# A change to a kernel

A Trainium2 kernel in Tile. Each change is traced through the code before it is run; then its result is given, and at the end why.

## The inputs

From the reference program:

~~~python
D_MODEL = 1024
BATCH = 1
SEQ = 1024
DEPTH = 1
PLE_DIM = 256
HG_HEADS = 4
HG_DK = 128
HG_DV = 128
HG_KW = HG_HEADS * HG_DK
HG_VW = HG_HEADS * HG_DV
HG_CHUNK = 64
FOX_HEADS = 8
FOX_DH = 64
FOX_W = FOX_HEADS * FOX_DH
FOX_BLOCK = 128
D_FF = ((-(-8 * D_MODEL // 3) + 255) // 256) * 256
EPS = 1e-6
OFF_HG_Q = 0
OFF_HG_F = OFF_HG_Q + HG_KW
OFF_HG_I = OFF_HG_F + HG_KW
OFF_HG_G = OFF_HG_I + HG_VW
OFF_FOX_Q = OFF_HG_G + HG_VW
OFF_FOX_K = OFF_FOX_Q + FOX_W
OFF_FOX_V = OFF_FOX_K + FOX_W
OFF_FOX_F = OFF_FOX_V + FOX_W
OFF_GATE = OFF_FOX_F + FOX_HEADS
IN_COLS = OFF_GATE + 2 * D_MODEL
kernel_name = "hgrn2_fox_gated_hybrid"
_drawn_inputs = setup_inputs
def setup_inputs(seed: int = 0) -> dict:
    key = jax.random.key(seed)
    ks = jax.random.split(key, 24)
    f32 = jnp.float32
    def w(k, shape, fan_in):
        return jax.random.normal(k, shape, f32) * (fan_in ** -0.5)
    def gain(k, shape):
        return 1.0 + 0.02 * jax.random.normal(k, shape, f32)
    return {
        "x": jax.random.normal(ks[0], (BATCH, SEQ, D_MODEL), f32),
        "p": jax.random.normal(ks[1], (DEPTH, BATCH, SEQ, PLE_DIM), f32),
        "norm_mix_g": gain(ks[2], (DEPTH, D_MODEL)),
        "w_in": w(ks[3], (DEPTH, D_MODEL, IN_COLS), D_MODEL),
        "hg_lb_logits": 0.1 * jax.random.normal(ks[4], (DEPTH + 1, HG_KW), f32),
        "hg_onorm_g": gain(ks[5], (DEPTH, HG_DV)),
        "fox_f_bias": jax.random.uniform(ks[6], (DEPTH, FOX_HEADS), f32, minval=1.0, maxval=4.0),
        "fox_q_norm_g": gain(ks[7], (DEPTH, FOX_DH)),
        "fox_k_norm_g": gain(ks[8], (DEPTH, FOX_DH)),
        "w_branch_a": w(ks[9], (DEPTH, HG_VW, D_MODEL), HG_VW),
        "w_branch_b": w(ks[10], (DEPTH, FOX_W, D_MODEL), FOX_W),
        "w_out": w(ks[11], (DEPTH, D_MODEL, D_MODEL), D_MODEL),
        "norm_ffn_g": gain(ks[12], (DEPTH, D_MODEL)),
        "w_ffn_gate": w(ks[13], (DEPTH, D_MODEL, D_FF), D_MODEL),
        "w_ffn_up": w(ks[14], (DEPTH, D_MODEL, D_FF), D_MODEL),
        "w_ffn_down": w(ks[15], (DEPTH, D_FF, D_MODEL), D_FF),
        "norm_ple_g": gain(ks[16], (DEPTH, D_MODEL)),
        "w_ple_gate": w(ks[17], (DEPTH, D_MODEL, D_MODEL), D_MODEL),
        "w_ple_proj": w(ks[18], (DEPTH, PLE_DIM, D_MODEL), PLE_DIM),
    }
def setup_inputs(seed=0):
    import zlib
    import numpy as np
    out = dict(_drawn_inputs(seed))
    spreads = {}
    factors = {'norm_mix_g': 5.052,
     'hg_lb_logits': 8.0,
     'hg_onorm_g': 7.57,
     'fox_q_norm_g': 8.0,
     'fox_k_norm_g': 8.0,
     'norm_ffn_g': 14.751,
     'norm_ple_g': 200.0,
     'w_ple_gate': 22.848,
     'p': 8.0,
     'w_ple_proj': 8.0}
    for name, (base, spread) in spreads.items():
        noise = np.random.default_rng([zlib.crc32(name.encode()), seed]).standard_normal(out[name].shape)
        drawn = base * np.exp(spread * noise) if base else spread * noise
        out[name] = __import__('jax').numpy.asarray(drawn.astype(out[name].dtype))
    for name, factor in factors.items():
        out[name] = (out[name] * factor).astype(out[name].dtype)
    return out
~~~

## The kernel

This version passes the check below. Parts that the changes do not touch are left out, as marked.

~~~python
import math
from contextlib import ExitStack
import numpy as np
import concourse.bass as bass
import concourse.tile as tile
from concourse import mybir
F32 = mybir.dt.float32
R = mybir.dt.float32r
U8 = mybir.dt.uint8
BF = mybir.dt.bfloat16
AF = mybir.ActivationFunctionType
ALU = mybir.AluOpType
AX = mybir.AxisListType
PSUM = bass.MemoryType.PSUM
DRAM = bass.MemoryType.DRAM
P = 128
T = 1024
D = 1024
KT = D // P
HALF = 512
D_FF = 2816
NFF = D_FF // P
HG_HEADS = 4
PAIRS = 4
EPS = 1e-6
NEG = -1.0e30
LEVELS = (64, 32, 16, 8, 4, 2, 1)
BIG = 2.0 ** 64
TINY = 2.0 ** -40
GROUP = 2
U_IN = 0
N_IN = 44
U_BR = U_IN + N_IN
U_OUT = U_BR + 8
U_GATE = U_OUT + 8
U_UP = U_GATE + NFF
U_DOWN = U_UP + NFF
U_PG = U_DOWN + NFF
U_PP = U_PG + 8
N_UNITS = U_PP + 2
C_ID, C_ONE, C_BLK, C_NH, C_SM = 0, 128, 129, 131, 163
S_MIX, S_FFN, S_PLE, S_LB, S_ON, S_GQ, S_GK, S_FB = 0, 8, 16, 24, 32, 33, 34, 35
N_SM = 36
N_CONST = C_SM + N_SM
M_DIAG, M_NAT, M_TR, N_MASK = 448, 576, 704, 832
def layer(ctx, tc, xT, pT, wts, wf_in, consts, masks, outT):
    nc = tc.nc
    dma = nc.sync.dma_start
    act = nc.scalar.activation
    tt = nc.vector.tensor_tensor
    stt = nc.vector.scalar_tensor_tensor
    ptt = nc.gpsimd.tensor_tensor
    pts = nc.gpsimd.tensor_scalar
    mm = nc.tensor.matmul
    const = ctx.enter_context(tc.tile_pool(name="const", bufs=1))
    wpool = ctx.enter_context(tc.tile_pool(name="wpool", bufs=3))
    xpool = ctx.enter_context(tc.tile_pool(name="xpool", bufs=32))
    psum = ctx.enter_context(tc.tile_pool(name="psum", bufs=2, space=PSUM))
    dram = ctx.enter_context(tc.tile_pool(name="dram", bufs=1, space=DRAM))
    def bank(tag, bufs):
        return psum.tile([P, HALF], F32, tag=tag, bufs=bufs, name=f"ps_{tag}")
    zbank = lambda: bank("z", 3)
    mbank = lambda: bank("m", 3)
    abank = lambda: bank("a", 2)
    cf = const.tile([P, N_CONST], F32, name="cf")
    cm = const.tile([P, 7 * 64 + P], U8, name="cm")
# ... lines 67 to 69 left out
    neghalf = cf[:, C_NH:C_NH + 32]
    sm = cf[:, C_SM:C_SM + N_SM]
    splits = {}
    def prep(u, pool=None, tag="w", bufs=None):
        if u in splits:
            return
        pl = pool or wpool
        raw = wpool.tile([P, D], F32, tag="raw", name="wraw")
        dma(raw, wts[u])
        hi = pl.tile([P, D], R, tag=tag + "hi", name="whi", bufs=bufs)
        lo = pl.tile([P, D], R, tag=tag + "lo", name="wlo", bufs=bufs)
        nc.scalar.copy(hi, raw)
        tt(lo, raw, hi.bitcast(F32), ALU.subtract)
        splits[u] = (hi, lo)
    order = []
    for h in range(HG_HEADS):
        order += [4 + h, h, 8 + h, 12 + h]
    for pr in range(PAIRS):
        order += [16 + pr, 20 + pr, 24 + pr]
    for j in range(8):
        order += [28 + j, 36 + j]
    order += [U_BR + j for j in range(8)] + [U_OUT + j for j in range(8)]
    for f in range(NFF):
        order += [U_GATE + f, U_UP + f]
    order += [U_PG + j for j in range(8)]
    pos = {u: i for i, u in enumerate(order)}
    def weight(u, ahead=2):
        for i in range(pos[u], min(pos[u] + ahead + 1, len(order))):
            prep(order[i])
        return splits.pop(u)
    def mm3(ps, w, x, k, first, last):
        mm(ps, w[0], x[0], start=first, stop=False)
        mm(ps, w[0], x[1], start=False, stop=False)
        mm(ps, w[1], x[0], start=False, stop=last)
    def project(u, xs, banks):
        hi, lo = weight(u)
        for h in range(2):
            n = len(xs[h])
            for k in range(n):
                s = slice(k * P, (k + 1) * P)
                mm3(banks[h], (hi[:, s], lo[:, s]), xs[h][k], k, k == 0, k == n - 1)
    def split_scaled(src, gain, h):
        hi = xpool.tile([P, HALF], R, tag="x", name="xhi")
        lo = xpool.tile([P, HALF], R, tag="x", name="xlo")
        act(hi, src, AF.Copy if gain is None else AF.Identity,
            scale=1.0 if gain is None else gain)
        if gain is None:
            tt(lo, src, hi.bitcast(F32), ALU.subtract)
        else:
            stt(lo, src, gain, hi.bitcast(F32), ALU.mult, ALU.subtract)
        return hi, lo
    def broadcast_rows(r8, h, ps):
        for q in range(4):
            c = h * 4 + q
            nc.tensor.transpose(ps[:, q * P:(q + 1) * P],
                                r8[:, c:c + 1].broadcast_to([P, P]), ident)
    def rms_stats(acc):
        ps = mbank()
        for b in range(8):
            mm(ps[:, b:b + 1], acc[:, b * P:(b + 1) * P], ones1, start=True, stop=True)
        nat = const.tile([P, 8], F32, tag="nat", name="nat")
        r8 = const.tile([P, 8], F32, tag="r8", name="r8")
        nc.vector.tensor_scalar(nat, ps[:, 0:8], 1.0 / D, EPS, ALU.mult, ALU.add)
        ptt(r8, nat, neghalf[:, 0:8], ALU.pow)
        return r8
    def rms_spread(r8):
        rb = const.tile([P, T], F32, tag="rb", name="rb")
        for h in range(2):
            pr = mbank()
            broadcast_rows(r8, h, pr)
            nc.scalar.copy(rb[:, h * HALF:(h + 1) * HALF], pr)
        return rb
    hv = lambda t, h: t[:, h * HALF:(h + 1) * HALF]
    order_pe = tc.manual_schedule(engines={mybir.EngineType.PE})
    order_pe.__enter__()
    zstack = ExitStack()
    zpool = zstack.enter_context(tc.tile_pool(name="zpool", bufs=4, side="right"))
    dma(cf, consts)
    hstack = ExitStack()
    hg = hstack.enter_context(tc.tile_pool(name="hg", bufs=2, side="right"))
    page = lambda tag, bufs=None: hg.tile([P, T], F32, tag=tag, bufs=bufs, name=tag)
    w2 = lambda: hg.tile([P, HALF], F32, tag="w2", bufs=4, name="w2")
    def halves(t):
        return [hv(t, 0), hv(t, 1)]
    hT = [[], []]
    acc = const.tile([P, T], F32, tag="rb", name="acc")
    first = [[zbank(), zbank()], [zbank(), abank()]]
    prep(order[0])
    for k in range(KT):
        xr = zpool.tile([P, T], F32, tag="z", name="xr") if k < 4 else page("GV"[k // 6])
        dma(xr, xT[k * P:(k + 1) * P, :])
        if k < 2:
            prep(order[k + 1])
        for h in range(2):
            hT[h].append(split_scaled(hv(xr, h), sm[:, S_MIX + k:S_MIX + k + 1], h))
        for i in range(2):
            hi, lo = splits[order[i]]
            ks = slice(k * P, (k + 1) * P)
            for h in range(2):
                mm3(first[i][h], (hi[:, ks], lo[:, ks]), hT[h][k], k, k == 0, k == KT - 1)
        act(xr if k else acc, xr, AF.Square)
        if k:
            (ptt if k % 2 else tt)(acc, acc, xr, ALU.add)
    for i in range(2):
        splits.pop(order[i])
    mf = zpool.tile([P, T], F32, tag="z", name="mf")
    dma(mf[:, 0:N_MASK], masks)
    nc.vector.tensor_copy(cm, mf[:, 0:M_NAT])
    identb = const.tile([P, P], BF, name="identb")
    nc.vector.tensor_copy(identb, ident)
    mnat = const.tile([P, P], BF, name="mnat")
    nc.vector.tensor_copy(mnat, mf[:, M_NAT:M_NAT + P])
    mtr = const.tile([P, P], BF, name="mtr")
    nc.vector.tensor_copy(mtr, mf[:, M_TR:M_TR + P])
    lb = const.tile([P, 4], F32, name="lb")
    oml = const.tile([P, 4], F32, name="oml")
    le = const.tile([P, 8], F32, name="le")
    lm = const.tile([P, 4], F32, name="lm")
# ... lines 188 to 196 left out
    gq8 = const.tile([P, 1], F32, name="gq8")
    nc.vector.tensor_scalar(gq8, sm[:, S_GQ:S_GQ + 1], 0.125, None, ALU.mult)
    def zproj(u, dst=None):
        hi, lo = weight(u)
        if dst is None:
            z = zpool.tile([P, T], F32, tag="z", name="z")
            dst = [hv(z, 0), hv(z, 1)]
        else:
            z = None
        for h in range(2):
            ps = zbank()
            for k in range(KT):
                s = slice(k * P, (k + 1) * P)
                mm3(ps, (hi[:, s], lo[:, s]), hT[h][k], k, k == 0, k == KT - 1)
                run_deferred()
                if k == KT - 1:
                    tt(dst[h], ps, hv(rb, h), ALU.mult)
                yield
        return z
# ... lines 216 to 218 left out
    def defer(n, fn):
        deferred.append([n, fn])
    def run_deferred():
        for d in deferred:
            d[0] -= 1
        while deferred and deferred[0][0] <= 0:
            deferred.pop(0)[1]()
    def fill(n):
        debt[0] += n
        while debt[0] >= 1 and stream:
            debt[0] -= 1
            if next(stream[0], stream) is stream:
                stream.pop(0)
    def drain():
        debt[0] = 0.0
        while stream:
            fill(1)
        while deferred:
            deferred.pop(0)[1]()
        debt[0] = 0.0
    ya = dram.tile([HALF, T], F32, name="ya")
    yb = dram.tile([HALF, T], F32, name="yb")
    S = hg.tile([P, 8, P], F32, tag="S", bufs=1, name="S")
    Kf = [hg.tile([P, T], F32, tag=f"Kt{i}", bufs=1, name="Kt") for i in range(2)]
# ... lines 243 to 245 left out
    def hg_project(h, out):
        Fp, Qp = page("F"), page("Q")
        if h:
            yield from zproj(4 + h, halves(Fp))
            for i, _ in enumerate(zproj(h, halves(Qp))):
                if i == 2 * KT - 1:
                    out.append([Fp, Qp, None, None, page("b")])
                yield
            zv = yield from zproj(8 + h)
        else:
            out.append([Fp, Qp, None, None, page("b")])
            zv = zpool.tile([P, T], F32, tag="z", name="z")
            for i, t in enumerate((Fp, Qp)):
                for g in range(2):
                    tt(hv(t, g), first[i][g], hv(rb, g), ALU.mult)
            for g in range(2):
                tt(hv(zv, g), third[g], hv(rb, g), ALU.mult)
        Gp = page("G")
        Vp = page("V").rearrange("p (a b) -> p a b", b=P)
        out[h][2:4] = Vp, Gp
        def turn_v(g):
            ps = mbank()
            for q in range(4):
                c = g * 4 + q
                nc.tensor.transpose(ps[:, q * P:(q + 1) * P], zv[:, c * P:(c + 1) * P], ident)
            nc.scalar.copy(Vp[:, g * 4:g * 4 + 4, :].rearrange("p a b -> p (a b)"), ps)
        defer(4, lambda: turn_v(0))
        defer(7, lambda: turn_v(1))
        yield from zproj(12 + h, halves(Gp))
    def hg_decay(h, Fp, Qp, Vp, Gp, b):
        act(Fp, Fp, AF.Sigmoid)
        t = zpool.tile([P, T], F32, tag="z", name="t")
        act(t, Qp, AF.Sigmoid)
        nc.vector.tensor_scalar(Fp, Fp, oml[:, h:h + 1], lb[:, h:h + 1], ALU.mult, ALU.add)
        M = zpool.tile([P, T], F32, tag="z", name="M")
# ... lines 281 to 289 left out
    def hg_gain(Gp):
        t = zpool.tile([P, T], F32, tag="z", name="t")
        act(t, Gp, AF.Sigmoid)
        stt(Gp, Gp, sm[:, S_ON:S_ON + 1], t, ALU.mult, ALU.mult)
    def hg_mix(h, Fp, Qp, Vp, Gp, b):
        K = page("K", 1)
        pts(K, Fp, -1.0, 1.0, ALU.mult, ALU.add)
        for li, hf in enumerate(LEVELS):
# ... lines 298 to 301 left out
            Qt = hg.tile([P, HALF], F32, tag="Qt", name="Qt")
# ... lines 303 to 340 left out
        E = page("w4", 3)
# ... lines 342 to 360 left out
        KH = hg.tile([P, 8, P], F32, tag="w4", bufs=3, name="KH")
# ... lines 362 to 369 left out
        el = const.tile([P, 8], F32, tag="el", name="el")
# ... lines 371 to 374 left out
        for g in range(2):
# ... lines 376 to 381 left out
            for q in range(n):
                c = g * 4 + q
                s = hg.tile([P, P], F32, tag="st", bufs=8, name="st")
# ... lines 385 to 389 left out
        nat = const.tile([P, 8], F32, tag="nat", name="nat")
        r8 = const.tile([P, 8], F32, tag="r8", name="r8")
# ... lines 392 to 422 left out
    def fox_project(pr, i):
        z = yield from zproj(16 + 4 * i + pr)
        raws[pr].append(z)
    crow = dram.tile([16, T], F32, name="crow")
    def fox_gates():
# ... lines 428 to 432 left out
        nc.scalar.copy(wfs[:, :, 0:8], wfv)
        tt(wfs[:, :, 32:40], wfv, wfs[:, :, 0:8].bitcast(F32), ALU.subtract)
        c1 = page("Q")[0:8]
        c2 = page("F")[0:8]
        for h in range(2):
            ps = zbank()
            for k in range(KT):
                for i in range(2):
                    mm(ps[0:40], wfs[:, k, :], hT[h][k][i], start=(k == 0 and i == 0),
                       stop=(k == KT - 1 and i == 1))
                yield
            nc.vector.tensor_copy(hv(c1, h), ps[32:40])
            tt(hv(c1, h), ps[0:8], hv(c1, h), ALU.add)
        tt(c1, c1, rb[0:8], ALU.mult)
        nc.vector.tensor_scalar(c1, c1, sm[0:8, S_FB:S_FB + 1], None, ALU.add)
        stt(c2, c1, -1.0, c1, ALU.mult, ALU.max)
        act(c2, c2, AF.Exp, scale=-1.0)
        act(c2, c2, AF.Ln, bias=1.0)
        nc.vector.tensor_scalar(c1, c1, 0.0, -1.0, ALU.min, ALU.mult)
        tt(c1, c1, c2, ALU.add)
        one8 = cf[0:8, C_ONE:C_ONE + 1].broadcast_to([8, T])
        nc.vector.tensor_tensor_scan(c2, one8, c1, 0.0, ALU.mult, ALU.add)
        chi = page("G")[0:8].bitcast(R)
        clo = c1.bitcast(R)
        nc.scalar.copy(chi, c2)
        tt(clo, c2, chi.bitcast(F32), ALU.subtract)
        dma(crow[0:8], chi.bitcast(F32))
        dma(crow[8:16], clo.bitcast(F32))
    third = [abank(), mbank()]
    hi, lo = weight(order[2])
    for h in range(2):
        for k in range(KT):
            ks = slice(k * P, (k + 1) * P)
            mm3(third[h], (hi[:, ks], lo[:, ks]), hT[h][k], k, k == 0, k == KT - 1)
        if h == 0:
            r8 = rms_stats(acc)
    rb = rms_spread(r8)
    heads = []
    stream.append(hg_project(0, heads))
    drain()
    hg_decay(0, *heads[0])
    for h in range(HG_HEADS):
        if h + 1 < HG_HEADS:
            stream.append(hg_project(h + 1, heads))
        else:
            stream.append(fox_gates())
            for i in range(3):
                stream.append(fox_project(0, i))
        hg_mix(h, *heads[h])
        drain()
    hstack.close()
    fstack = ExitStack()
    fx = fstack.enter_context(tc.tile_pool(name="fx", bufs=2, side="right", reuse_waits="tile"))
    f2 = lambda dt=F32: fx.tile([P, HALF], dt, tag="w2", bufs=4, name="w2")
    fb = lambda t: t.bitcast(F32)
    QA = [fx.tile([P, T], R, tag=f"QA{i}", bufs=1, name="QA") for i in range(2)]
    KA = [fx.tile([P, T], R, tag=f"KA{i}", bufs=1, name="KA") for i in range(2)]
    QB = [fx.tile([P, T], R, tag=f"QB{i}", bufs=1, name="QB") for i in range(2)]
    KB = [fx.tile([P, T], R, tag=f"KB{i}", bufs=1, name="KB") for i in range(2)]
    VH = fx.tile([P, 8, 192], R, tag="VH", bufs=1, name="VH")
    VL = fx.tile([P, 8, 192], R, tag="VL", bufs=1, name="VL")
# ... lines 494 to 499 left out
    def fox_stats(pr, i):
        z = raws[pr][i]
        pst = mbank()
        for h in range(2):
            sq = f2()
# ... lines 505 to 508 left out
        nat = const.tile([P, 16], F32, tag="nat16", name="nat16")
        r16 = const.tile([P, 16], F32, tag="r16", name="r16")
        nc.vector.tensor_scalar(nat, pst[:, 0:16], 1.0 / 64, EPS, ALU.mult, ALU.add)
        ptt(r16, nat, neghalf[:, 0:16], ALU.pow)
        rx = fx.tile([P, 16, 64], F32, tag="rx", bufs=1, name="rx")
        nc.vector.tensor_copy(rx, r16.unsqueeze(2).broadcast_to([P, 16, 64]))
        staged[pr, i] = rx
    def fox_norm(pr, i):
        z = raws[pr][i]
        rx = staged[pr, i]
        hi = fx.tile([P, T], R, tag="stg", bufs=2, name="hi")
        lo = z.bitcast(R)
        gain = gq8 if i == 0 else sm[:, S_GK:S_GK + 1]
# ... lines 522 to 561 left out
    def fox_mix(pr, steps, before):
# ... lines 563 to 565 left out
        u = const.tile([P, 16], F32, tag="u", name="u")
        u2 = const.tile([P, 8], F32, tag="u2", name="u2")
# ... lines 568 to 588 left out
        uh = const.tile([16, P], R, tag="uh", name="uh")
        ul = const.tile([16, P], R, tag="ul", name="ul")
# ... lines 591 to 596 left out
        LAG = 3
        count = 0
        late = []
        for h in range(2):
# ... lines 601 to 603 left out
            def weigh():
                i, a, off, n, ph, pl = pend.pop(0)
                vs = slice(a * 64, a * 64 + P)
                mm(av[a][:, off:], VH[:, i, vs], ph[:, 0:n], start=i == 0, stop=False)
                mm(av[a][:, off:], VH[:, i, vs], pl[:, 0:n], start=False, stop=False)
                mm(av[a][:, off:], VL[:, i, vs], ph[:, 0:n], start=False, stop=i == nblk - 1)
            for i in range(nblk):
# ... lines 611 to 614 left out
                for a in range(2):
# ... lines 616 to 621 left out
                    p = fx.tile([P, HALF], F32, tag="p", bufs=2, name="p")
                    ph = fx.tile([P, HALF], R, tag="ph", bufs=3, name="ph")
                    pl = fx.tile([P, HALF], R, tag="pl", bufs=3, name="pl")
                    act(p[:, 0:n], ps[:, 0:n], AF.Exp)
                    pts(ph[:, 0:n], p[:, 0:n], 1.0, 0.0, ALU.mult, ALU.add)
                    tt(pl[:, 0:n], p[:, 0:n], fb(ph[:, 0:n]), ALU.subtract)
                    pend.append((i, a, t0 - h * HALF, n, ph, pl))
                    fill(0.75)
                    if len(pend) >= LAG:
                        weigh()
                    count += 1
                    if count in steps:
                        steps[count]()
                    if late and count % 2:
                        late.pop(0)()
            while pend:
                weigh()
# ... lines 639 to 642 left out
            nc.vector.tensor_copy(den[64:128], av[1][0:64])
            nc.scalar.copy(y[0:64], av[0][0:64])
            nc.scalar.copy(y[64:128], av[1][64:128])
            def divide(q, h=h, den=den, y=y):
                s = slice(q * P, (q + 1) * P)
                nc.vector.reciprocal(den[:, s], den[:, s])
                tt(y[:, s], y[:, s], den[:, s], ALU.mult)
                if q == 3:
                    dma(yb[pr * P:(pr + 1) * P, h * HALF:(h + 1) * HALF], y)
            late += [lambda q=q, f=divide: f(q) for q in range(4)]
        return late
    gates = {}
    gorder = [(j, ab) for j in range(8) for ab in range(2)]
    def gate_project(j, ab, pool):
        if pool is zpool:
            t = yield from zproj(28 + ab * 8 + j)
            gates[j, ab] = [hv(t, 0), hv(t, 1)]
        else:
            t = [pool.tile([P, HALF], F32, tag="g", bufs=32, name="g") for _ in range(2)]
            yield from zproj(28 + ab * 8 + j, t)
            gates[j, ab] = t
    NZ = 3
    stream.append(fox_project(1, 0))
    fox_stats(0, 0)
    fill(4)
# ... lines 668 to 674 left out
    for pr in range(PAIRS):
        steps = {}
        if pr + 1 < PAIRS:
            for i in range(1 if pr == 0 else 0, 3):
                stream.append(fox_project(pr + 1, i))
            nx = pr + 1
            steps = {12: lambda: fox_stats(nx, 0), 15: lambda: fox_norm(nx, 0),
                     18: lambda: fox_stats(nx, 1), 21: lambda: fox_norm(nx, 1)}
        else:
            for j, ab in gorder[:NZ]:
                stream.append(gate_project(j, ab, zpool))
        late = fox_mix(pr, steps, late)
        drain()
    for f in late:
        f()
    fstack.close()
    gstack = ExitStack()
    gp = gstack.enter_context(tc.tile_pool(name="gp", bufs=32, reuse_waits="tile"))
    tstack = ExitStack()
    tp = tstack.enter_context(tc.tile_pool(name="tp", bufs=2, side="right", reuse_waits="tile"))
    for j, ab in gorder[NZ:]:
        stream.append(gate_project(j, ab, gp))
    drain()
    order_pe.__exit__(None, None, None)
    yT = [[], []]
    for k in range(8):
        src = ya if k < 4 else yb
        kk = k % 4
        t = tp.tile([P, T], F32, tag="y", bufs=2, name="y")
        dma(t, src[kk * P:(kk + 1) * P, :])
        for h in range(2):
            yT[h].append(split_scaled(hv(t, h), None, h))
    mT = [[], []]
    for j in range(8):
        hi, lo = weight(U_BR + j)
        for h in range(2):
            b2 = [zbank(), zbank()]
            for ab in range(2):
                for k in range(4):
                    kk = ab * 4 + k
                    s = slice(kk * P, (kk + 1) * P)
                    mm3(b2[ab], (hi[:, s], lo[:, s]), yT[h][kk], k, k == 0, k == 3)
            ga, gb = gates[j, 0][h], gates[j, 1][h]
            act(ga, ga, AF.Sigmoid)
            act(gb, gb, AF.Sigmoid)
            t1 = tp.tile([P, HALF], F32, tag="t1", name="t1")
            t2 = tp.tile([P, HALF], F32, tag="t2", name="t2")
            tt(t1, b2[0], ga, ALU.mult)
            tt(t2, b2[1], gb, ALU.mult)
            ptt(t1, t1, t2, ALU.add)
            mh = gp.tile([P, HALF], R, tag="g", bufs=32, name="mh")
            ml = gp.tile([P, HALF], R, tag="g", bufs=32, name="ml")
            nc.scalar.copy(mh, t1)
            tt(ml, t1, mh.bitcast(F32), ALU.subtract)
            mT[h].append((mh, ml))
    tstack.close()
    zstack.close()
    x1p = ctx.enter_context(tc.tile_pool(name="x1p", bufs=8, side="right"))
    x1 = []
    fT = [[], []]
    squares = [None]
    def residual_norm(j, h, t, g0, xs, acc):
        xs[h].append(split_scaled(t, sm[:, g0 + j:g0 + j + 1], h))
        if j == 0:
            act(hv(acc, h), t, AF.Square)
        else:
            if h == 0:
                squares[0] = wpool.tile([P, T], F32, tag="raw", name="sq")
            sq = hv(squares[0], h)
            act(sq, t, AF.Square)
            ptt(hv(acc, h), hv(acc, h), sq, ALU.add)
    acc = const.tile([P, T], F32, tag="rb", name="acc")
    for j in range(8):
        t = x1p.tile([P, T], F32, tag="x1", name="x1")
        dma(t, xT[j * P:(j + 1) * P, :])
        banks = [zbank(), zbank()]
        project(U_OUT + j, mT, banks)
        for h in range(2):
            tt(hv(t, h), banks[h], hv(t, h), ALU.add)
            residual_norm(j, h, hv(t, h), S_FFN, fT, acc)
        x1.append(t)
    gstack.close()
    rb = rms_spread(rms_stats(acc))
    astack = ExitStack()
    ap = astack.enter_context(tc.tile_pool(name="ap", bufs=2))
    groups = [list(range(g, min(g + GROUP, NFF))) for g in range(0, NFF, GROUP)]
    hp = [[], []]
    acc2 = None
    def ffn_up(f):
        bg = [zbank(), zbank()]
        project(U_GATE + f, fT, bg)
        s = []
        for h in range(2):
            t = ap.tile([P, HALF], F32, tag="s", bufs=4, name="s")
            tt(t, bg[h], hv(rb, h), ALU.mult)
            act(t, t, AF.Silu)
            ptt(t, t, hv(rb, h), ALU.mult)
            s.append(t)
        bu = [zbank(), zbank()]
        project(U_UP + f, fT, bu)
        out = []
        for h in range(2):
            tt(s[h], bu[h], s[h], ALU.mult)
            ah = ap.tile([P, HALF], R, tag="ah", bufs=3 * GROUP, name="ah")
            al = ap.tile([P, HALF], R, tag="al", bufs=3 * GROUP, name="al")
            nc.scalar.copy(ah, s[h])
            tt(al, s[h], ah.bitcast(F32), ALU.subtract)
            out.append((ah, al))
        return out
    def ffn_down(grp, acts, last):
        nonlocal acc2
        for f in grp:
            prep(U_DOWN + f, ap, "d", 4)
        ws = [splits.pop(U_DOWN + f) for f in grp]
        if last:
            acc2 = const.tile([P, T], F32, tag="rb", name="acc")
        for j in range(8):
            s = slice(j * P, (j + 1) * P)
            for h in range(2):
                ps = mbank() if (j + h) % 2 else abank()
                for i in range(len(grp)):
                    mm3(ps, (ws[i][0][:, s], ws[i][1][:, s]), acts[i][h], i, i == 0,
                        i == len(grp) - 1)
                t = hv(x1[j], h)
                tt(t, ps, t, ALU.add)
                if last:
                    residual_norm(j, h, t, S_PLE, hp, acc2)
    prev = None
    for grp in groups:
        acts = [ffn_up(grp[0])]
        if prev is not None:
            ffn_down(*prev, False)
        acts += [ffn_up(f) for f in grp[1:]]
        prev = (grp, acts)
    for i in range(2):
        prep(U_PG + i)
    ffn_down(*prev, True)
    pT2 = [[], []]
    wp = []
    for k in range(2):
        t = wpool.tile([P, T], F32, tag="raw", name="pr")
        dma(t, pT[k * P:(k + 1) * P, :])
        for h in range(2):
            a = ap.tile([P, HALF], F32, tag="s", bufs=4, name="pa").bitcast(R)
            b = ap.tile([P, HALF], R, tag="al" if h else "ah", bufs=3 * GROUP, name="pb")
            nc.scalar.copy(a, hv(t, h))
            tt(b, hv(t, h), a.bitcast(F32), ALU.subtract)
            pT2[h].append((a, b))
        prep(U_PP + k, ap, "d", 4)
        wp.append(splits.pop(U_PP + k))
    def ple_project(j):
        bp = [mbank(), abank()]
        s = slice(j * P, (j + 1) * P)
        for h in range(2):
            for k in range(2):
                mm3(bp[h], (wp[k][0][:, s], wp[k][1][:, s]), pT2[h][k], k, k == 0, k == 1)
        return bp
    for j in range(8):
        bg = [zbank(), zbank()]
        project(U_PG + j, hp, bg)
        bp = ple_project(j)
        if j == 0:
            rb2 = rms_spread(rms_stats(acc2))
        for h in range(2):
            t = ap.tile([P, HALF], F32, tag="al" if h else "ah", bufs=3 * GROUP, name="o")
            tt(t, bg[h], hv(rb2, h), ALU.mult)
            act(t, t, AF.Sigmoid)
            tt(t, bp[h], t, ALU.mult)
            tt(t, t, hv(x1[j], h), ALU.add)
            dma(outT[j * P:(j + 1) * P, h * HALF:(h + 1) * HALF], t)
    astack.close()
def _tiles(w):
    k, n = w.shape
    return w.reshape(k // P, P, n // P, P).transpose(2, 1, 0, 3).reshape(n // P, P, k)
def _constants():
    c = np.zeros((P, C_SM), np.float32)
# ... lines 851 to 856 left out
    m = np.zeros((P, N_MASK), np.float32)
    for li, hf in enumerate(LEVELS):
        col = np.arange(64)
        m[:, li * 64:(li + 1) * 64] = (i[:, None] // (2 * hf) == col[None, :] // hf) & (i[:, None] % (2 * hf) < hf)
    m[:, M_DIAG:M_DIAG + P] = np.eye(P)
    m[:, M_NAT:M_NAT + P] = np.where(i[None, :] > i[:, None], NEG, 0.0)
    m[:, M_TR:M_TR + P] = np.where(i[:, None] > i[None, :], NEG, 0.0)
    return c, m
def kernel(**inputs):
    import concourse.bacc as _bacc
    from concourse.bass_utils import run_bass_kernel_spmd as _run
    a = {k: np.asarray(v) for k, v in inputs.items()}
    col = lambda v: v.reshape(-1, P).T
    w_in = a["w_in"][0]
    big = np.concatenate([w_in[:, 0:3584], w_in[:, 3592:]], axis=1)
    br = np.concatenate([a["w_branch_a"][0], a["w_branch_b"][0]], axis=0)
    units = np.concatenate(
        [_tiles(big), _tiles(br), _tiles(a["w_out"][0]), _tiles(a["w_ffn_gate"][0]),
         _tiles(a["w_ffn_up"][0]), a["w_ffn_down"][0].reshape(NFF, P, D),
         _tiles(a["w_ple_gate"][0]), a["w_ple_proj"][0].reshape(2, P, D)], axis=0)
    wf = w_in[:, 3584:3592].reshape(KT, P, 8).transpose(1, 0, 2).reshape(P, 64)
    c, m = _constants()
    sm = np.zeros((P, N_SM), np.float32)
# ... lines 880 to 894 left out
    args = [nc.dram_tensor(k, v.shape, mybir.dt.from_np(v.dtype), kind="ExternalInput").ap()
            for k, v in arrays.items()]
    args.append(nc.dram_tensor("outT", (D, T), F32, kind="ExternalOutput").ap())
# ... lines 898 to 902 left out
~~~

## The check

Each version is built for the chip and then run in the instruction-level simulator with its race detector on. The run must end, and the outputs must be finite and agree with the reference within bounds. A version can fail by a data race, a semaphore race, a deadlock, NaN or inf, wrong values, a read of memory that it has not written, or a refusal by the build. The simulator fills memory that was never written with NaN and refuses most reads of bytes that still belong to an earlier tile. Tile gives a tile its slot at its first write; tiles of one tag take their slots in the order in which the code first writes them, while other ready work may be reordered; a deadlock over slots is found when the kernel is built.

## Change 1, to the kernel above

~~~diff
--- before.py
+++ after.py
@@ -27,7 +27,6 @@
 LEVELS = (64, 32, 16, 8, 4, 2, 1)
 BIG = 2.0 ** 64
 TINY = 2.0 ** -40
-GROUP = 2
 U_IN = 0
 N_IN = 44
 U_BR = U_IN + N_IN
@@ -53,8 +52,8 @@
     pts = nc.gpsimd.tensor_scalar
     mm = nc.tensor.matmul
     const = ctx.enter_context(tc.tile_pool(name="const", bufs=1))
+    xpool = ctx.enter_context(tc.tile_pool(name="xpool", bufs=32))
     wpool = ctx.enter_context(tc.tile_pool(name="wpool", bufs=3))
-    xpool = ctx.enter_context(tc.tile_pool(name="xpool", bufs=32))
     psum = ctx.enter_context(tc.tile_pool(name="psum", bufs=2, space=PSUM))
     dram = ctx.enter_context(tc.tile_pool(name="dram", bufs=1, space=DRAM))
     def bank(tag, bufs):
@@ -74,7 +73,7 @@
         if u in splits:
             return
         pl = pool or wpool
-        raw = wpool.tile([P, D], F32, tag="raw", name="wraw")
+        raw = wpool.tile([P, D], F32, tag="raw", bufs=2, name="wraw")
         dma(raw, wts[u])
         hi = pl.tile([P, D], R, tag=tag + "hi", name="whi", bufs=bufs)
         lo = pl.tile([P, D], R, tag=tag + "lo", name="wlo", bufs=bufs)
@@ -89,13 +88,12 @@
     for j in range(8):
         order += [28 + j, 36 + j]
     order += [U_BR + j for j in range(8)] + [U_OUT + j for j in range(8)]
-    for f in range(NFF):
-        order += [U_GATE + f, U_UP + f]
     order += [U_PG + j for j in range(8)]
     pos = {u: i for i, u in enumerate(order)}
     def weight(u, ahead=2):
         for i in range(pos[u], min(pos[u] + ahead + 1, len(order))):
-            prep(order[i])
+            if (order[i] < U_GATE) == (u < U_GATE):
+                prep(order[i])
         return splits.pop(u)
     def mm3(ps, w, x, k, first, last):
         mm(ps, w[0], x[0], start=first, stop=False)
@@ -123,8 +121,8 @@
             c = h * 4 + q
             nc.tensor.transpose(ps[:, q * P:(q + 1) * P],
                                 r8[:, c:c + 1].broadcast_to([P, P]), ident)
-    def rms_stats(acc):
-        ps = mbank()
+    def rms_stats(acc, bank):
+        ps = bank()
         for b in range(8):
             mm(ps[:, b:b + 1], acc[:, b * P:(b + 1) * P], ones1, start=True, stop=True)
         nat = const.tile([P, 8], F32, tag="nat", name="nat")
@@ -132,10 +130,10 @@
         nc.vector.tensor_scalar(nat, ps[:, 0:8], 1.0 / D, EPS, ALU.mult, ALU.add)
         ptt(r8, nat, neghalf[:, 0:8], ALU.pow)
         return r8
-    def rms_spread(r8):
+    def rms_spread(r8, bank):
         rb = const.tile([P, T], F32, tag="rb", name="rb")
         for h in range(2):
-            pr = mbank()
+            pr = bank()
             broadcast_rows(r8, h, pr)
             nc.scalar.copy(rb[:, h * HALF:(h + 1) * HALF], pr)
         return rb
@@ -465,8 +463,8 @@
             ks = slice(k * P, (k + 1) * P)
             mm3(third[h], (hi[:, ks], lo[:, ks]), hT[h][k], k, k == 0, k == KT - 1)
         if h == 0:
-            r8 = rms_stats(acc)
-    rb = rms_spread(r8)
+            r8 = rms_stats(acc, mbank)
+    rb = rms_spread(r8, mbank)
     heads = []
     stream.append(hg_project(0, heads))
     drain()
@@ -658,7 +656,7 @@
             t = yield from zproj(28 + ab * 8 + j)
             gates[j, ab] = [hv(t, 0), hv(t, 1)]
         else:
-            t = [pool.tile([P, HALF], F32, tag="g", bufs=32, name="g") for _ in range(2)]
+            t = [pool.tile([P, HALF], F32, tag=f"g{h}", name="g") for h in range(2)]
             yield from zproj(28 + ab * 8 + j, t)
             gates[j, ab] = t
     NZ = 3
@@ -689,7 +687,7 @@
         f()
     fstack.close()
     gstack = ExitStack()
-    gp = gstack.enter_context(tc.tile_pool(name="gp", bufs=32, reuse_waits="tile"))
+    gp = gstack.enter_context(tc.tile_pool(name="gp", bufs=16, reuse_waits="tile"))
     tstack = ExitStack()
     tp = tstack.enter_context(tc.tile_pool(name="tp", bufs=2, side="right", reuse_waits="tile"))
     for j, ab in gorder[NZ:]:
@@ -722,106 +720,230 @@
             tt(t1, b2[0], ga, ALU.mult)
             tt(t2, b2[1], gb, ALU.mult)
             ptt(t1, t1, t2, ALU.add)
-            mh = gp.tile([P, HALF], R, tag="g", bufs=32, name="mh")
-            ml = gp.tile([P, HALF], R, tag="g", bufs=32, name="ml")
+            mh = gp.tile([P, HALF], R, tag=f"g{h}", name="mh")
+            ml = gp.tile([P, HALF], R, tag=f"g{h}", name="ml")
             nc.scalar.copy(mh, t1)
             tt(ml, t1, mh.bitcast(F32), ALU.subtract)
             mT[h].append((mh, ml))
     tstack.close()
     zstack.close()
-    x1p = ctx.enter_context(tc.tile_pool(name="x1p", bufs=8, side="right"))
+    x1d = dram.tile([D, T], F32, name="x1d")
+    qstack = ExitStack()
+    xq = qstack.enter_context(tc.tile_pool(name="xq", bufs=10, side="right", reuse_waits="tile"))
+    ostack = ExitStack()
+    op = ostack.enter_context(tc.tile_pool(name="op", bufs=3, side="right", reuse_waits="tile"))
+    slots = []
+    def xslot():
+        n = len(slots)
+        if n < 32:
+            t = xpool.tile([P, HALF], R, tag="x", name="xo")
+        elif n < 42:
+            t = xq.tile([P, HALF], R, tag="x", name="xo")
+        else:
+            t = xb.tile([P, HALF], R, tag="x", name="xo")
+        slots.append(t)
+        return t
+    def split_to(src, gain, hi, lo):
+        if gain is None:
+            nc.scalar.copy(hi, src)
+            tt(lo, src, hi.bitcast(F32), ALU.subtract)
+        else:
+            act(hi, src, AF.Identity, scale=gain)
+            stt(lo, src, gain, hi.bitcast(F32), ALU.mult, ALU.subtract)
+        return hi, lo
+    fB = {n: [None] * 4 for n in ("b11", "b21", "b22", "t1", "t2", "t3", "t4")}
+    w5 = lambda: op.tile([P, HALF], F32, tag="w5", bufs=3, name="w5")
+    def out_project(j):
+        t = op.tile([P, T], F32, tag="x1", bufs=3, name="x1")
+        dma(t, xT[j * P:(j + 1) * P, :])
+        banks = [zbank(), zbank()]
+        project(U_OUT + j, mT, banks)
+        for h in range(2):
+            tt(hv(t, h), banks[h], hv(t, h), ALU.add)
+            if j == 0:
+                act(hv(acc, h), hv(t, h), AF.Square)
+            else:
+                sq = w5()
+                act(sq, hv(t, h), AF.Square)
+                ptt(hv(acc, h), hv(acc, h), sq, ALU.add)
+        dma(x1d[j * P:(j + 1) * P, :], t)
+        return t
+    def operand(n, k, src, gain):
+        fB[n][k] = split_to(src, gain, xslot(), xslot())
+    def operands_upper(k, xa):
+        ga = sm[:, S_FFN + k:S_FFN + k + 1]
+        operand("b11", k, hv(xa, 0), ga)
+        d = w5()
+        tt(d, hv(xa, 1), hv(xa, 0), ALU.subtract)
+        operand("t1", k, d, ga)
+        nc.vector.tensor_scalar(d, d, ga, None, ALU.mult)
+        return d
+    def operands_lower(k, xa, xc, d):
+        ga = sm[:, S_FFN + k:S_FFN + k + 1]
+        gc = sm[:, S_FFN + k + 4:S_FFN + k + 5]
+        operand("b21", k, hv(xc, 0), gc)
+        operand("b22", k, hv(xc, 1), gc)
+        stt(d, hv(xc, 1), gc, d, ALU.mult, ALU.subtract)
+        operand("t2", k, d, None)
+        e = w5()
+        nc.vector.tensor_scalar(e, hv(xa, 1), ga, None, ALU.mult)
+        stt(e, hv(xc, 1), gc, e, ALU.mult, ALU.subtract)
+        operand("t3", k, e, None)
+        stt(d, hv(xc, 0), gc, d, ALU.mult, ALU.subtract)
+        operand("t4", k, d, None)
+    acc = const.tile([P, T], F32, tag="rb", name="acc")
+    for k in range(3):
+        xa = out_project(k)
+        d = operands_upper(k, xa)
+        xc = out_project(k + 4)
+        operands_lower(k, xa, xc, d)
+    xa = out_project(3)
+    xc = out_project(7)
+    gstack.close()
+    bstack = ExitStack()
+    xb = bstack.enter_context(tc.tile_pool(name="xb", bufs=14, reuse_waits="tile"))
+    d = operands_upper(3, xa)
+    order_pe = tc.manual_schedule(engines={mybir.EngineType.PE})
+    order_pe.__enter__()
+    astack = ExitStack()
+    ap = astack.enter_context(tc.tile_pool(name="ap", bufs=2, reuse_waits="tile"))
+    hid = dram.tile([D_FF, T], F32, name="hid")
+    w6 = lambda: bp.tile([P, HALF], F32, tag="w6", name="w6")
+    w7 = lambda: ap.tile([P, HALF], F32, tag="w7", bufs=4, name="w7")
+    def ffn_weights(f):
+        rp = wpool if f % 2 == 0 else ap
+        rg = rp.tile([P, D], F32, tag="raw", bufs=2, name="rg")
+        dma(rg, wts[U_GATE + f])
+        ru = rp.tile([P, D], F32, tag="raw", bufs=2, name="ru")
+        dma(ru, wts[U_UP + f])
+        g = split_to(rg, None, wpool.tile([P, D], R, tag="whi", name="ghi"),
+                     wpool.tile([P, D], R, tag="wlo", name="glo"))
+        u = split_to(hv(ru, 1), None, hv(wpool.tile([P, D], R, tag="whi", name="uhi"), 0),
+                     hv(wpool.tile([P, D], R, tag="wlo", name="ulo"), 0))
+        ptt(hv(ru, 1), hv(ru, 0), hv(ru, 1), ALU.add)
+        ptt(hv(ru, 0), hv(rg, 0), hv(ru, 0), ALU.subtract)
+        tt(hv(rg, 0), hv(ru, 1), hv(rg, 0), ALU.subtract)
+        tt(hv(rg, 1), hv(rg, 1), hv(rg, 0), ALU.subtract)
+        a = split_to(ru, None, ap.tile([P, D], R, tag="shi", name="sahi"),
+                     ap.tile([P, D], R, tag="slo", name="salo"))
+        b = split_to(rg, None, ap.tile([P, D], R, tag="shi", name="sbhi"),
+                     ap.tile([P, D], R, tag="slo", name="sblo"))
+        return {"a11": (g, 0), "a12": (g, 1), "a22": (u, 0), "s3": (a, 0), "s1": (a, 1),
+                "s2": (b, 0), "s4": (b, 1)}
+    def block(n, w, x):
+        (hi, lo), half = w
+        ps = (zbank, mbank)[n % 2]()
+        for k in range(4):
+            s = slice(half * HALF + k * P, half * HALF + (k + 1) * P)
+            mm3(ps, (hi[:, s], lo[:, s]), x[k], k, k == 0, k == 3)
+        return ps
+    wnext = ffn_weights(0)
+    operands_lower(3, xa, xc, d)
+    ostack.close()
+    bp = astack.enter_context(tc.tile_pool(name="bp", bufs=8, reuse_waits="tile"))
+    for f in range(NFF):
+        w = wnext
+        p1, p5 = w7(), w7()
+        nc.scalar.copy(p1, block(f, w["a11"], fB["b11"]))
+        q5 = block(f + 1, w["s1"], fB["t1"])
+        nc.scalar.copy(p5, q5)
+        c11, u2, u4 = w6(), w6(), w6()
+        tt(c11, block(f, w["a12"], fB["b21"]), p1, ALU.add)
+        if f == 0:
+            r8 = rms_stats(acc, abank)
+        tt(u2, block(f + 1, w["s2"], fB["t2"]), p1, ALU.add)
+        if f == 0:
+            rb = rms_spread(r8, abank)
+        tt(u4, q5, u2, ALU.add)
+        tt(c11, c11, hv(rb, 0), ALU.mult)
+        if f + 1 < NFF:
+            wnext = ffn_weights(f + 1)
+        tt(u4, block(f, w["s4"], fB["b22"]), u4, ALU.add)
+        tt(u4, u4, hv(rb, 1), ALU.mult)
+        tt(u2, block(f + 1, w["s3"], fB["t3"]), u2, ALU.add)
+        ptt(p5, u2, p5, ALU.add)
+        for s, h in ((c11, 0), (u4, 1)):
+            act(s, s, AF.Silu)
+            ptt(s, s, hv(rb, h), ALU.mult)
+        tt(u2, block(f, w["a22"], fB["t4"]), u2, ALU.add)
+        tt(c11, c11, u2, ALU.mult)
+        tt(u4, u4, p5, ALU.mult)
+        for h, s in ((0, c11), (1, u4)):
+            dma(hid[f * P:(f + 1) * P, h * HALF:(h + 1) * HALF], s)
+    astack.close()
+    bstack.close()
+    qstack.close()
+    x1p = ctx.enter_context(tc.tile_pool(name="x1p", bufs=8, side="right", reuse_waits="tile"))
+    dq = ctx.enter_context(tc.tile_pool(name="dq", bufs=4, reuse_waits="tile"))
+    dp = ctx.enter_context(tc.tile_pool(name="dp", bufs=3, reuse_waits="tile"))
+    hp = [[], []]
     x1 = []
-    fT = [[], []]
-    squares = [None]
-    def residual_norm(j, h, t, g0, xs, acc):
-        xs[h].append(split_scaled(t, sm[:, g0 + j:g0 + j + 1], h))
+    acc = const.tile([P, T], F32, tag="rb", name="acc")
+    def residual_norm(j, h, t):
+        hp[h].append(split_scaled(t, sm[:, S_PLE + j:S_PLE + j + 1], h))
         if j == 0:
             act(hv(acc, h), t, AF.Square)
         else:
-            if h == 0:
-                squares[0] = wpool.tile([P, T], F32, tag="raw", name="sq")
-            sq = hv(squares[0], h)
+            sq = dp.tile([P, HALF], F32, tag="o", bufs=4, name="sq")
             act(sq, t, AF.Square)
             ptt(hv(acc, h), hv(acc, h), sq, ALU.add)
-    acc = const.tile([P, T], F32, tag="rb", name="acc")
-    for j in range(8):
-        t = x1p.tile([P, T], F32, tag="x1", name="x1")
-        dma(t, xT[j * P:(j + 1) * P, :])
-        banks = [zbank(), zbank()]
-        project(U_OUT + j, mT, banks)
-        for h in range(2):
-            tt(hv(t, h), banks[h], hv(t, h), ALU.add)
-            residual_norm(j, h, hv(t, h), S_FFN, fT, acc)
-        x1.append(t)
-    gstack.close()
-    rb = rms_spread(rms_stats(acc))
-    astack = ExitStack()
-    ap = astack.enter_context(tc.tile_pool(name="ap", bufs=2))
-    groups = [list(range(g, min(g + GROUP, NFF))) for g in range(0, NFF, GROUP)]
-    hp = [[], []]
-    acc2 = None
-    def ffn_up(f):
-        bg = [zbank(), zbank()]
-        project(U_GATE + f, fT, bg)
-        s = []
-        for h in range(2):
-            t = ap.tile([P, HALF], F32, tag="s", bufs=4, name="s")
-            tt(t, bg[h], hv(rb, h), ALU.mult)
-            act(t, t, AF.Silu)
-            ptt(t, t, hv(rb, h), ALU.mult)
-            s.append(t)
-        bu = [zbank(), zbank()]
-        project(U_UP + f, fT, bu)
-        out = []
-        for h in range(2):
-            tt(s[h], bu[h], s[h], ALU.mult)
-            ah = ap.tile([P, HALF], R, tag="ah", bufs=3 * GROUP, name="ah")
-            al = ap.tile([P, HALF], R, tag="al", bufs=3 * GROUP, name="al")
-            nc.scalar.copy(ah, s[h])
-            tt(al, s[h], ah.bitcast(F32), ALU.subtract)
-            out.append((ah, al))
-        return out
-    def ffn_down(grp, acts, last):
-        nonlocal acc2
-        for f in grp:
-            prep(U_DOWN + f, ap, "d", 4)
-        ws = [splits.pop(U_DOWN + f) for f in grp]
-        if last:
-            acc2 = const.tile([P, T], F32, tag="rb", name="acc")
-        for j in range(8):
-            s = slice(j * P, (j + 1) * P)
-            for h in range(2):
-                ps = mbank() if (j + h) % 2 else abank()
-                for i in range(len(grp)):
-                    mm3(ps, (ws[i][0][:, s], ws[i][1][:, s]), acts[i][h], i, i == 0,
-                        i == len(grp) - 1)
-                t = hv(x1[j], h)
-                tt(t, ps, t, ALU.add)
-                if last:
-                    residual_norm(j, h, t, S_PLE, hp, acc2)
-    prev = None
-    for grp in groups:
-        acts = [ffn_up(grp[0])]
-        if prev is not None:
-            ffn_down(*prev, False)
-        acts += [ffn_up(f) for f in grp[1:]]
-        prev = (grp, acts)
-    for i in range(2):
-        prep(U_PG + i)
-    ffn_down(*prev, True)
+    def down_operands(half, f):
+        if half == 0 and f < 2:
+            raw = hv(wpool.tile([P, D], F32, tag="raw", bufs=2, name="dr"), 0)
+            hi = hv(wpool.tile([P, D], R, tag="whi", name="dhi"), 0)
+            lo = hv(wpool.tile([P, D], R, tag="wlo", name="dlo"), 0)
+        else:
+            raw = dp.tile([P, HALF], F32, tag="dr", name="dr")
+            hi = dp.tile([P, HALF], R, tag="dhi", name="dhi")
+            lo = dp.tile([P, HALF], R, tag="dlo", name="dlo")
+        dma(raw, wts[U_DOWN + f][:, half * HALF:(half + 1) * HALF])
+        w = split_to(raw, None, hi, lo)
+        raw = wpool.tile([P, T], F32, tag="raw", bufs=2, name="ar")
+        dma(raw, hid[f * P:(f + 1) * P, :])
+        return w, [split_scaled(hv(raw, h), None, h) for h in range(2)]
     pT2 = [[], []]
     wp = []
-    for k in range(2):
-        t = wpool.tile([P, T], F32, tag="raw", name="pr")
-        dma(t, pT[k * P:(k + 1) * P, :])
-        for h in range(2):
-            a = ap.tile([P, HALF], F32, tag="s", bufs=4, name="pa").bitcast(R)
-            b = ap.tile([P, HALF], R, tag="al" if h else "ah", bufs=3 * GROUP, name="pb")
-            nc.scalar.copy(a, hv(t, h))
-            tt(b, hv(t, h), a.bitcast(F32), ALU.subtract)
-            pT2[h].append((a, b))
-        prep(U_PP + k, ap, "d", 4)
-        wp.append(splits.pop(U_PP + k))
+    def ple_operands():
+        for k in range(2):
+            t = wpool.tile([P, T], F32, tag="raw", bufs=2, name="pr")
+            dma(t, pT[k * P:(k + 1) * P, :])
+            for h in range(2):
+                pT2[h].append(split_to(hv(t, h), None,
+                                       dq.tile([P, HALF], R, tag="ph", name="ph"),
+                                       dq.tile([P, HALF], R, tag="pl", name="pl")))
+            prep(U_PP + k, dq, "pp", 2)
+            wp.append(splits.pop(U_PP + k))
+    def down_order():
+        for half in range(2):
+            for f in (range(NFF) if half == 0 else range(NFF - 1, -1, -1)):
+                yield half, f
+    todo = list(down_order())
+    ready = [down_operands(*todo[i]) for i in range(2)]
+    for n, (half, f) in enumerate(todo):
+        w, a = ready.pop(0)
+        first, last = n % NFF == 0, n % NFF == NFF - 1
+        if first:
+            banks = [[zbank(), zbank()], [zbank(), mbank()], [mbank(), mbank()], [abank(), abank()]]
+        if n + 2 < len(todo):
+            ready.append(down_operands(*todo[n + 2]))
+        if n == NFF + 4:
+            ple_operands()
+        for jj in range(4):
+            s = slice(jj * P, (jj + 1) * P)
+            for h in range(2):
+                mm3(banks[jj][h], (w[0][:, s], w[1][:, s]), a[h], f, first, last)
+        if first:
+            for jj in range(4):
+                t = x1p.tile([P, T], F32, tag="x1", name="x1")
+                dma(t, x1d[(half * 4 + jj) * P:(half * 4 + jj + 1) * P, :])
+                x1.append(t)
+        if last:
+            for jj in range(4):
+                j = half * 4 + jj
+                for h in range(2):
+                    t = hv(x1[j], h)
+                    tt(t, banks[jj][h], t, ALU.add)
+                    residual_norm(j, h, t)
     def ple_project(j):
         bp = [mbank(), abank()]
         s = slice(j * P, (j + 1) * P)
@@ -829,20 +951,23 @@
             for k in range(2):
                 mm3(bp[h], (wp[k][0][:, s], wp[k][1][:, s]), pT2[h][k], k, k == 0, k == 1)
         return bp
+    bps = [ple_project(0), ple_project(1)]
     for j in range(8):
         bg = [zbank(), zbank()]
         project(U_PG + j, hp, bg)
-        bp = ple_project(j)
+        bp = bps.pop(0)
+        if 0 < j < 7:
+            bps.append(ple_project(j + 1))
         if j == 0:
-            rb2 = rms_spread(rms_stats(acc2))
-        for h in range(2):
-            t = ap.tile([P, HALF], F32, tag="al" if h else "ah", bufs=3 * GROUP, name="o")
-            tt(t, bg[h], hv(rb2, h), ALU.mult)
+            rb = rms_spread(rms_stats(acc, mbank), mbank)
+        for h in range(2):
+            t = dp.tile([P, HALF], F32, tag="o", bufs=4, name="o")
+            tt(t, bg[h], hv(rb, h), ALU.mult)
             act(t, t, AF.Sigmoid)
             tt(t, bp[h], t, ALU.mult)
             tt(t, t, hv(x1[j], h), ALU.add)
             dma(outT[j * P:(j + 1) * P, h * HALF:(h + 1) * HALF], t)
-    astack.close()
+    order_pe.__exit__(None, None, None)
 def _tiles(w):
     k, n = w.shape
     return w.reshape(k // P, P, n // P, P).transpose(2, 1, 0, 3).reshape(n // P, P, k)
~~~

### Trace

1. Hunks in order.
 - `GROUP` goes.
 - `xpool` moves ahead of `wpool`.
 - Tag `raw` goes from 3 to 2 slots.
 - `order` loses the FFN units, and `weight` prefetches only on one side of `U_GATE`.
 - `rms_stats`/`rms_spread` take a bank function.
 - Tag `g` becomes `g0`/`g1`, 16 slots each.
 - The residual goes to DRAM `x1d`, and `xslot` hands out operand tiles from `xpool`, `xq` and `xb`.
 - Gate/up becomes a seven-product block scheme writing `hid`, under manual PE order.
 - The down projection holds all eight PSUM banks per half.
 - PLE projections run one step early.

2. Do the `raw` users agree on the slot count? `prep`, `rg`/`ru`, `dr`, `ar` and `pr` all say `bufs=2`. Whether left-out `fox_gates` lines touch that tag is not visible. Each raw tile dies after its split, so two slots only narrow the overlap.

3. Does `weight` still work when `out_project` visits 0,4,1,5,2,6,3,7 while `order` lists U_OUT 0 to 7? Call 0 preps 0,1,2; call 4 preps 4,5,6; call 1 preps 3; call 5 preps 7. Call 2 finds 4 already popped and preps it again; call 6 adds nothing, since the next unit is U_PG and is filtered; call 3 re-preps 5; call 7 adds nothing.
 Allocation order is 0,1,2,4,5,6,3,7,4',5' over three `whi` slots. Use 0 frees 4's slot, use 4 frees 5's, use 1 frees 6's, use 5 frees 3's, use 2 frees 7's. Each tile is allocated before its own use, and PE is outside manual order here. Tiles 4' and 5' have no matmul reader; a release depends only on the accessors that exist, so their slots return after the split. This is wasted work, without a cycle.

4. Gate slots: 13 gate pairs enter `gp`, so `g0` holds 13. At j=0 `mh`,`ml` make 15. At j=1 `mh` makes 16, and `ml` needs one more; gate (1,1), the first in `gp`, was read by `tt(t2, b2[1], gb, ALU.mult)` just before. From j=2 two gates die for each two new tiles; at j=7 all 16 are operands. `g1` counts identically, so no tile is stranded.

5. Operand slots: each k makes 2+5 operands, hence 14 tiles. Three trips give 42 = 32 `xpool` + 10 `xq`, and k=3 fills the 14 of `xb`. `xb` is assigned before `operands_upper(3, xa)`, the first call with n=42. The 32 earlier `yT` tiles are finished by the branch matmuls. For `w5`, `d` keeps one slot while two `sq` tiles pass and then `e`; three suffice.

6. Space in KiB besides `const`. Out projection: 64 + 32 + 64 (`gp`) + 20 (`xq`) + 18 (`op`) = 198. The passing head phase already held 64 + 36 + 16 plus at least 84 of printed `hg` tags, 200 or more, with the same `const`. FFN before `ostack.close()`: 64+32+28+32+20+18 = 194; afterwards `bp` adds 16 for 18 removed. Down: 64+32+32+32+26 = 186. The new peak is below one that builds.

7. Is the algebra right? With A11, A12 the gate's K halves and A21, A22 the up's: `ru` half 1 becomes A21+A22 = S1, `ru` half 0 becomes A11-A21 = S3, `rg` half 0 becomes S1-A11 = S2, `rg` half 1 becomes A12-S2 = S4. `g` and `u` are split before these overwrites in code order, so the dependency holds. The map puts S3,S1 in `a` and S2,S4 in `b`, as named.
 Moving side: t1 = B12-B11 scaled by `ga`, t2 = B22-t1, t3 = B22-B12, t4 = B21-t2. Then `c11` = A11B11+A12B21; U2 = P1+S2t2; `u4` = U2+P5+S4B22 = gate half 1; `u2` = U2+S3t3; `p5` = that + P5 = up half 1; `u2` + A22t4 = up half 0, the sign of t4 making the final add correct. Silu is multiplied by `rb` again, which supplies the up factor's norm.

8. Does manual PE order block in FFN? At f=0 the banks go z,m,z,m,z,m,z. `q5` keeps one m bank until `tt(u4, q5, u2, ALU.add)`, needing only the next m block; the third m serves s3. `rms_stats` uses a-banks. `rb` needs the slot of `acc`, which ends with the stats matmuls already issued.
 Weights: f+1's `ghi` takes the third slot, and `uhi` takes f's `ghi` after the a12 block, already in the stream. f+1's `shi` waits for s3/s4 of f, which do not read f+1. Middle f=11 swaps z and m; f=21 builds nothing further. Only PE is pinned, so ACT's Silu can pass a split waiting for a slot. `w6` first writes run c11,u2,u4, as created.

9. New operands: every `tt` on a block has one PSUM input, respecting the Trainium skill's PSUM rule that VectorE may take at most one tensor from PSUM. `ptt` operands are all SBUF. `hv(ru, 1)` in-place adds keep equal ranges. `ulo`/`uhi` half 1 is never written, but `"a22": (u, 0)` slices only the `hv` view's 0:512.

10. Down loop: n=0,1 weights use `wpool`, later ones three `dp` slots; n+2 needs n-1 released. Activations take four `x` slots per trip. After n=21, 16 `hp` tiles stay, leaving 16 for four trips; at n=43 the last 16 fit when operands die. Banks are 3z+3m+2a = 8; n=22 waits for the eight `tt` reads, which need only `x1d` loads and past matmuls. Each group has its own bank, and `start` is set only at n%22==0. `hid` and `x1d` are written in full at each f and j, and are tracked tiles.

11. PLE: `bps` holds two m and two a banks. At j=0 stats and both spreads cycle through the third m bank, each freed by a read that needs nothing later on PE. At j=1 `ple_project(2)` waits for j=0's reads, whose `rb` is already issued. Appends at j=1..6 give units 2..7, and j=7 pops the last. `pT2` is filled at n=26, before `ple_project(0)`. `dp` tag `o` has four short-lived slots.

12. Remaining doubt: rounding. The sums of operands add some cancellation error to three-term splits; bounds are not printed, but the split keeps both parts. The riskiest access is the re-prepped U_OUT weight in `wpool`, closed by releases that depend only on existing accessors. No certain fault is found, and the forecast is a pass.

Verdict before the run: it passes the check (chance of passing: 83 in 100).

### Result

The version passed the check.

## Why change 1 passed

A near version deadlocked:

~~~text
DeadlockException: Deadlock detected!
Tile wraw_622 (needed by I-623, InstDMACopy from kernel.py::77) is waiting for a slot of tag 'raw' of pool 'wpool' (bufs=2); all of that tag's slots are held by wraw_425, wraw_526.
Tile whi_427 (needed by I-429, InstTensorCopy from kernel.py::80) is waiting for a slot of tag 'whi' (without tag= or offset=, a tile's tag is its name) of pool 'wpool' (bufs=3); all of that tag's slots are held by whi_124, whi_329, whi_335.
Tile ps_a_363 (needed by I-364, InstMatmult from kernel.py::127) is waiting for a slot of tag 'a' of pool 'psum' (bufs=2); all of that tag's slots are held by ps_a_325, ps_a_84.
[cut]
~~~

From that version to this one (the hunks that bear on the fault; 8 others are left out):

~~~diff
--- before.py
+++ after.py
@@ -122,6 +122,6 @@
             nc.tensor.transpose(ps[:, q * P:(q + 1) * P],
                                 r8[:, c:c + 1].broadcast_to([P, P]), ident)
-    def rms_stats(acc):
-        ps = abank()
+    def rms_stats(acc, bank):
+        ps = bank()
         for b in range(8):
             mm(ps[:, b:b + 1], acc[:, b * P:(b + 1) * P], ones1, start=True, stop=True)
@@ -131,8 +131,8 @@
         ptt(r8, nat, neghalf[:, 0:8], ALU.pow)
         return r8
-    def rms_spread(r8):
+    def rms_spread(r8, bank):
         rb = const.tile([P, T], F32, tag="rb", name="rb")
         for h in range(2):
-            pr = abank()
+            pr = bank()
             broadcast_rows(r8, h, pr)
             nc.scalar.copy(rb[:, h * HALF:(h + 1) * HALF], pr)
@@ -464,6 +464,6 @@
             mm3(third[h], (hi[:, ks], lo[:, ks]), hT[h][k], k, k == 0, k == KT - 1)
         if h == 0:
-            r8 = rms_stats(acc)
-    rb = rms_spread(r8)
+            r8 = rms_stats(acc, mbank)
+    rb = rms_spread(r8, mbank)
     heads = []
     stream.append(hg_project(0, heads))
@@ -957,12 +952,13 @@
                 mm3(bp[h], (wp[k][0][:, s], wp[k][1][:, s]), pT2[h][k], k, k == 0, k == 1)
         return bp
-    bps = [ple_project(0)]
-    bps.append(ple_project(1))
+    bps = [ple_project(0), ple_project(1)]
     for j in range(8):
         bg = [zbank(), zbank()]
         project(U_PG + j, hp, bg)
         bp = bps.pop(0)
+        if 0 < j < 7:
+            bps.append(ple_project(j + 1))
         if j == 0:
-            rb = rms_spread(rms_stats(acc))
+            rb = rms_spread(rms_stats(acc, mbank), mbank)
         for h in range(2):
             t = dp.tile([P, HALF], F32, tag="o", bufs=4, name="o")
~~~

The easiest place to break is the head phase. `first[1][1]` and `third[0]` hold both slots of tag `a`. Their only readers, `tt(hv(t, g), first[i][g], hv(rb, g), ALU.mult)` and the `zv` product, need `rb`, and `rb` is made by `rms_spread` from `rms_stats`. The near version took the statistics bank with `ps = abank()`. The message shows this: `ps_a_363` (matmul I-364) waits while `ps_a_325` and `ps_a_84` hold the tag. By creation order, those two are likely `third[0]` and `first[1][1]`.

PE order is manual there, so the second half of `third` sits behind the blocked matmul. It keeps `whi_124`, likely `order[2]`, and the `whi` and `raw` waits follow as consequences.

This version passes `mbank`. Tag `m` has three slots and carries statistics, `third[1]` and two spreads. Statistics frees its slot by a read that does not need `rb`, so the second spread fits. The original kernel was protected by `ps = mbank()` and `pr = mbank()` written inside the helpers.

The near PLE code also held both `a` banks in `bps` before `rms_stats(acc)`. That would be a second cycle, not run. `rms_spread(rms_stats(acc, mbank), mbank)` removes it too. The rule comes from the code, and the message confirms it.

On a chip. No chip run of this version is shown, and a pass in the simulator leaves that open.

The trace in hindsight. Steps 8 and 11 decided most of it: they show the FFN and PLE statistics getting a bank without waiting for a reader of `rb`. The head call with `mbank`, where the near version locked, was never traced; step 1 only lists the new argument.

Step 3 is false in "Call 0 preps 0,1,2". `weight(U_BR + 6)` has already prepared U_OUT unit 0 and `weight(U_BR + 7)` unit 1, so call 0 prepares only 2. The allocation order it derives still holds.

Step 2 left a possible `raw` use in `fox_gates` open, and step 12 the rounding; for the simulator the pass settles both.

To carry over. When a helper's PSUM tag changes under manual PE order, list at each call which live tiles hold that tag and whether their readers need the helper's own result.
